# A change to a kernel

A Trainium2 kernel in Tile. Each change is traced through the code before it is run; then its result is given, and at the end why.

## The inputs

From the reference program:

~~~python
D_MODEL = 2048
BATCH = 1
SEQ = 256
DEPTH = 2
HEAD_DIM = 128
N_HEADS = D_MODEL // HEAD_DIM
N_HEADS_FOX = N_HEADS // 2
N_HEADS_DIL = N_HEADS - N_HEADS_FOX
DILATED_PATTERNS = ((128, 1), (512, 4), (2048, 16))
N_HEADS_NSA = N_HEADS
N_KV_NSA = 4
CMP_BLOCK = 32
CMP_STRIDE = 16
SLC_BLOCK = 64
N_SELECT = 16
WINDOW_NSA = 512
Q_BLOCK = 128
NSA_Q_BLOCK = 32
ROPE_THETA = 500000.0
ROPE_DIM = HEAD_DIM // 4
D_FF = 4 * D_MODEL
EPS = 1e-6
NEG = -1e30
FORCED_SCORE = 1e9
SCALE = HEAD_DIM ** -0.5
N_EVEN = (DEPTH + 1) // 2
N_ODD = DEPTH // 2
FOX_W = N_HEADS_FOX * HEAD_DIM
DIL_W = N_HEADS_DIL * HEAD_DIM
EVEN_IN = 4 * FOX_W + N_HEADS_FOX + 3 * DIL_W
Q_NSA_W = N_HEADS_NSA * HEAD_DIM
KV_NSA_W = N_KV_NSA * HEAD_DIM
ODD_IN = Q_NSA_W + 6 * KV_NSA_W + 3 * N_HEADS_NSA
kernel_name = 'hybrid_fox_dilated_nsa_trunk'
_drawn_inputs = setup_inputs
def setup_inputs(seed: int = 0) -> dict:
    key = jax.random.key(seed)
    keys = iter(jax.random.split(key, 40))
    def nrm(shape, scale):
        return jax.random.normal(next(keys), shape, jnp.float32) * scale
    def gain(shape):
        return 1.0 + 0.02 * jax.random.normal(next(keys), shape, jnp.float32)
    D = D_MODEL
    return {
        'x': nrm((BATCH, SEQ, D), 1.0),
        'ln_mix_g': gain((DEPTH, D)),
        'ln_mlp_g': gain((DEPTH, D)),
        'w_mlp_up': nrm((DEPTH, D, D_FF), D ** -0.5),
        'w_mlp_down': nrm((DEPTH, D_FF, D), D_FF ** -0.5),
        'even_w_in': nrm((N_EVEN, D, EVEN_IN), D ** -0.5),
        'even_b_f': nrm((N_EVEN, N_HEADS_FOX), 0.1),
        'even_w_out': nrm((N_EVEN, FOX_W + DIL_W, D), (FOX_W + DIL_W) ** -0.5),
        'even_g_q_fox': gain((N_EVEN, HEAD_DIM)),
        'even_g_k_fox': gain((N_EVEN, HEAD_DIM)),
        'even_g_q_dil': gain((N_EVEN, HEAD_DIM)),
        'even_g_k_dil': gain((N_EVEN, HEAD_DIM)),
        'odd_w_in': nrm((N_ODD, D, ODD_IN), D ** -0.5),
        'odd_w_out': nrm((N_ODD, Q_NSA_W, D), Q_NSA_W ** -0.5),
        'odd_phi_k_pe': nrm((N_ODD, CMP_BLOCK, HEAD_DIM), 0.1),
        'odd_phi_k_w1': nrm((N_ODD, CMP_BLOCK * HEAD_DIM, HEAD_DIM), (CMP_BLOCK * HEAD_DIM) ** -0.5),
        'odd_phi_k_w2': nrm((N_ODD, HEAD_DIM, HEAD_DIM), HEAD_DIM ** -0.5),
        'odd_phi_v_pe': nrm((N_ODD, CMP_BLOCK, HEAD_DIM), 0.1),
        'odd_phi_v_w1': nrm((N_ODD, CMP_BLOCK * HEAD_DIM, HEAD_DIM), (CMP_BLOCK * HEAD_DIM) ** -0.5),
        'odd_phi_v_w2': nrm((N_ODD, HEAD_DIM, HEAD_DIM), HEAD_DIM ** -0.5),
        'odd_g_q': gain((N_ODD, HEAD_DIM)),
        'odd_g_kc': gain((N_ODD, HEAD_DIM)),
        'odd_g_ks': gain((N_ODD, HEAD_DIM)),
        'odd_g_kw': gain((N_ODD, HEAD_DIM)),
    }
def setup_inputs(seed=0):
    import zlib
    import numpy as np
    out = dict(_drawn_inputs(seed))
    spreads = {}
    factors = {'ln_mix_g': 5.054,
     'even_b_f': 4.992,
     'even_g_q_fox': 8.0,
     'even_g_k_fox': 8.0,
     'even_g_q_dil': 8.0,
     'even_g_k_dil': 8.0,
     'odd_phi_k_pe': 8.0,
     'odd_phi_v_pe': 7.899,
     'odd_g_q': 8.0,
     'odd_g_kc': 8.0,
     'odd_g_ks': 8.0,
     'odd_g_kw': 8.0}
    for name, (base, spread) in spreads.items():
        noise = np.random.default_rng([zlib.crc32(name.encode()), seed]).standard_normal(out[name].shape)
        drawn = base * np.exp(spread * noise) if base else spread * noise
        out[name] = jnp.asarray(drawn.astype(out[name].dtype))
    for name, factor in factors.items():
        out[name] = (out[name] * factor).astype(out[name].dtype)
    return out
~~~

## The kernel

This version passes the check below. Parts that the changes do not touch are left out, as marked.

~~~python
import math
from contextlib import ExitStack
import numpy as np
import concourse.bass as bass
import concourse.tile as tile
from concourse import mybir
from concourse._compat import with_exitstack
F32 = mybir.dt.float32
F32R = mybir.dt.float32r
AF = mybir.ActivationFunctionType
ALU = mybir.AluOpType
AX = mybir.AxisListType
S = 256
D = 2048
DFF = 8192
HD = 128
KT = D // 128
NT = KT // 2
ROOM = 2
NB = D // 512
EPS = 1e-6
NEG = -1e30
SCALE = HD ** -0.5
NCMP = 15
ROPE = 32
FOX_W = 1024
class Layout:
    def __init__(self, items):
        self.at, n = {}, 0
        for name, w in items:
            self.at[name] = (n, w)
            n += w
        self.width = n
    def __call__(self, t, name):
        a, w = self.at[name]
        return t[:, a:a + w]
ROPED = ("qd", "kd", "oq", "oks", "okw", "okc")
VEC = Layout(
# ... lines 39 to 41 left out
ROWS = Layout([("row_" + n, ROPE) for n in ROPED] + [("swp_" + n, ROPE) for n in ROPED])
CON = Layout([("mask", 384), ("lc", 384), ("mc", 2 * NCMP), ("m01", 2 * NCMP)])
ROT = Layout([("cos", 2 * ROPE), ("sin", 2 * ROPE), ("cosc", ROPE), ("sinc", ROPE), ("triu", 256)])
def constants():
    c = {CON: np.zeros((128, CON.width), np.float32), ROT: np.zeros((128, ROT.width), np.float32)}
    def put(name, a):
        for lay in c:
            if name in lay.at:
                at, w = lay.at[name]
                c[lay][:a.shape[0], at:at + w] = a
    inv = (1.0 / (np.float32(500000.0) ** (np.arange(0, ROPE, 2, dtype=np.float32) / np.float32(ROPE)))).astype(np.float32)
    def tables(pos):
        ang = pos.astype(np.float32)[:, None] * inv
        cs, sn = np.cos(ang).astype(np.float32), np.sin(ang).astype(np.float32)
        return np.concatenate([cs, cs], 1), np.concatenate([-sn, sn], 1)
# ... lines 57 to 59 left out
    a, b = tables(np.tile(np.arange(NCMP) * 16 + 31, 4))
# ... lines 61 to 66 left out
    def lc(dist):
        n = ((dist >= 0) & (dist <= 128)).astype(int)
        n += (dist >= 0) & (dist % 4 == 0) & (dist // 4 <= 128)
        n += (dist >= 0) & (dist % 16 == 0) & (dist // 16 <= 128)
        return np.where(n > 0, np.log(np.maximum(n, 1)), NEG).astype(np.float32)
# ... lines 72 to 78 left out
class Task:
    def __init__(self, gen):
        self.gen, self.ready, self.when, self.kind, self.done = gen, 0, None, None, False
class Background:
    APART = {"s": 4, "t": 3, "o": 5, "d": 3}
    def __init__(self):
        self.tasks, self.t, self.last = [], 0, {}
    def spawn(self, gen, delay=2):
        task = Task(gen)
        task.ready = self.t + delay
        self.tasks.append(task)
        return task
    def step(self, task):
        try:
            wait = next(task.gen)
            wait, task.kind = wait if isinstance(wait, tuple) else (wait, None)
            task.ready, task.when = (self.t, wait) if callable(wait) else (self.t + wait, None)
        except StopIteration:
            task.done = True
            self.tasks.remove(task)
    def slot(self, room=1):
        self.t += 1
        for task in sorted(self.tasks, key=lambda x: x.ready):
            k = task.kind
            if (room and task.ready <= self.t and (task.when is None or task.when())
                    and (k is None or self.last.get(k, -99) + self.APART[k] <= self.t)):
                if k:
                    self.last[k] = self.t
                self.step(task)
                room -= 1
    def need(self, *tasks):
        while any(not x.done for x in tasks):
            self.slot()
@with_exitstack
def trunk_kernel(ctx: ExitStack, tc: tile.TileContext, x, w_up, w_down, even_w_in, even_w_out,
                 odd_w_in, odd_w_out, k_w1, k_w2, v_w1, v_w2, vec, rows, con, rot_in, ident_in, out):
    nc = tc.nc
    pool = ctx.enter_context(tc.tile_pool(name="sb", bufs=1))
    psum = ctx.enter_context(tc.tile_pool(name="ps", bufs=1, space=bass.MemoryType.PSUM))
    ctx.enter_context(tc.manual_schedule())
    def sb(name, shape, dt=F32):
        return pool.tile(shape, dt, name=name)
    bank = [psum.tile([128, 512], F32, name=f"bank{i}") for i in range(8)]
# ... lines 122 to 127 left out
    NRAW, NHL = 3, 4
# ... lines 129 to 131 left out
    T = [sb(f"t{i}", [128, 1024]) for i in range(10)]
    SQ = [sb(f"sq{i}", [128, 512]) for i in range(2)]
    NHT = 8
    WARM = 2
    SM = [sb(f"sm{i}", [128, 384]) for i in range(NHT)]
# ... lines 137 to 145 left out
    def load_x(a, b):
        nc.sync.dma_start(xs[:, :, a * 128:b * 128], xv[:, :, a * 128:b * 128])
    def load_tables():
        nc.scalar.dma_start(T[8][:, :ROWS.width], rows)
        nc.scalar.dma_start(T[9][:, :ROT.width], rot_in)
        nc.scalar.dma_start(cons, con)
# ... lines 152 to 159 left out
    def chunk(pieces):
        chunks.append(pieces)
        return len(chunks) - 1
    def weight_chunk(w, k0, nk, segs):
        width = sum(n for _, n in segs)
        pieces, at = [], 0
        for c0, n in segs:
            src = w[k0 * 128:(k0 + nk) * 128, c0:c0 + n].rearrange("(k p) c -> p k c", p=128)
            pieces.append((nk, width, at, n, src))
            at += n
        return chunk(pieces)
    X_WITH = {(0, 0): (0, 2), (0, 1): (2, 4), (1, 0): (4, 8), (2, 0): (8, 12), (2, 1): (12, 16)}
    def load(c):
        r = raw[c % NRAW]
        for k0 in range(2 if c <= 2 else 1):
            if (c, k0) in X_WITH:
                load_x(*X_WITH[c, k0])
            for nk, width, at, n, src in chunks[c]:
                dst = r[:, :nk * width].rearrange("p (k c) -> p k c", k=nk)[:, :, at:at + n]
                ks = slice(k0, k0 + 1) if c <= 2 else slice(0, nk)
                nc.sync.dma_start(dst[:, ks], src[:, ks])
    def split(u):
        c, off, cols, gen, _ = units[u]
        r = raw[c % NRAW][:, off:off + cols]
        h, lo = wh[u % NHL][:, :cols], wl[u % NHL][:, :cols]
        for i in (range(0, cols, 512) if u == 0 else (None,)):
            at = slice(i, i + 512) if u == 0 else slice(0, cols)
            nc.scalar.activation(h[:, at], r[:, at], AF.Copy)
            if u:
                yield
            nc.vector.tensor_tensor(lo[:, at], r[:, at], h[:, at], ALU.subtract)
        left[c] -= 1
    left = []
    def run():
# ... lines 194 to 197 left out
        def loads():
            nonlocal loaded
            while loaded < len(chunks) and (loaded < NRAW or left[loaded - NRAW] == 0):
                load(loaded)
                loaded += 1
        def ahead(u):
            return split(u) if u < len(units) and units[u][4] else iter(())
        loads()
        first = norms[0].tasks[0]
        for u in range(NHL - 1):
            if not first.done:
                bg.step(first)
            for _ in ahead(u):
                pass
            loads()
        load_tables()
        for u, (c, _, _, gen, is_split) in enumerate(units):
            rest = ahead(u + NHL - 1)
            next(rest, None)
            for _ in gen(u):
                bg.slot(2 if u < NT else ROOM)
                next(rest, None)
            for _ in rest:
                pass
            if not is_split:
                left[c] -= 1
            loads()
    def a_units(w, segs, lhs, kts, evac, banks, pre=None, nk=4):
# ... lines 226 to 228 left out
        for i0 in range(0, len(kts), nk):
            group = kts[i0:i0 + nk]
            assert group == list(range(group[0], group[0] + nk))
            ci = weight_chunk(w, group[0], nk, segs)
            step = per if ci else 1
            for j0 in range(0, nk, step):
                ks = group[j0:j0 + step]
                def gen(u, ks=ks, per=step, first=(i0 + j0 == 0), last=(i0 + j0 + step >= len(kts))):
# ... lines 237 to 243 left out
                    if first or last:
                        for hf in range(2):
                            o = bks[hf]
                            for n, k in enumerate(ks):
                                st = first and n == 0
                                nc.tensor.matmul(o, lhs(k, 0, hf), h[:, n], start=st, stop=False)
                                nc.tensor.matmul(o, lhs(k, 0, hf), lo[:, n], start=False, stop=False)
                                nc.tensor.matmul(o, lhs(k, 1, hf), h[:, n], start=False,
                                                 stop=last and n == len(ks) - 1)
                                if n < len(ks) - 1:
                                    yield
                            if last:
                                evac(hf, o)
                            yield
                    else:
                        for n, k in enumerate(ks):
                            for i, (part, w_) in enumerate(((0, h), (0, lo), (1, h))):
                                for hf in range(2):
                                    nc.tensor.matmul(bks[hf], lhs(k, part, hf), w_[:, n], start=False, stop=False)
                                    if 2 * i + hf in (2, 5):
                                        yield
                units.append((ci, j0 * width, step * width, gen, True))
    def wide_units(w, segs, lhs, evac, banks, pre):
        for i0 in range(0, KT, 2):
            ci = weight_chunk(w, i0, 2, segs)
            for k in (i0, i0 + 1):
                def gen(u, k=k):
                    pre([k])
                    h, lo = wh[u % NHL], wl[u % NHL]
                    for cb in range(2):
                        at = slice(cb * 512, cb * 512 + 512)
                        for hf in range(2):
                            o = banks[2 * cb + hf]
                            nc.tensor.matmul(o, lhs(k, 0, hf), h[:, at], start=k == 0, stop=False)
                            nc.tensor.matmul(o, lhs(k, 0, hf), lo[:, at], start=False, stop=False)
                            nc.tensor.matmul(o, lhs(k, 1, hf), h[:, at], start=False, stop=k == KT - 1)
                            if k == KT - 1:
                                evac(cb, hf, o)
                            yield
                units.append((ci, (k - i0) * 1024, 1024, gen, True))
    def t_units(w, c0, m, rhs, evac, pre):
        ci = weight_chunk(w, 0, KT, [(c0, m)])
        def gen(u):
# ... lines 287 to 290 left out
            for k in range(KT):
                nc.tensor.matmul(o, h[:, k], rhs(k), start=k == 0, stop=False)
                nc.tensor.matmul(o[:, :S], lo[:, k], rhs(k)[:, :S], start=False, stop=k == KT - 1)
                if k % 4 == 3 and k < KT - 1:
                    yield
            a, b = T[8][:m, 0:S], T[8][:m, S:2 * S]
            nc.scalar.activation(a, o[:, S:], AF.Copy)
            nc.vector.tensor_tensor(b, o[:, :S], a, ALU.add)
            def turn():
                t = rotate("tp", bank[3:5])
                for hf in range(2):
                    nc.tensor.transpose(t[:, hf * m:(hf + 1) * m], b[:, hf * 128:(hf + 1) * 128], ident[:m, :m])
                for hf in range(2):
                    evac(hf, t[:, hf * m:(hf + 1) * m])
                yield 2
# ... lines 306 to 308 left out
    turned = []
    def blocks(dst, src):
        nc.vector.transpose(dst.rearrange("p (q j i) -> p q j i", q=4, j=4), src.rearrange("p (j q i) -> p q j i", j=4, q=4))
    def across(dst, src, a):
        for q in range(4):
            nc.sync.dma_start(dst[32 * q:32 * q + 32].rearrange("i (s a c) -> i s a c", a=4, c=128)[:, :, a],
                              src[32 * a:32 * a + 32].rearrange("i (s q c) -> i s q c", q=4, c=128)[:, :, q])
    class Norm:
        def __init__(self, name, gain):
            self.gain = gain
            self.ss = sb("ss_" + name, [128, 2, NB])
            self.r = sb("r_" + name, [128, 6])
            self.r2 = sb("r2_" + name, [128, 2])
            self.tasks = {}
            self.rtask = None
        def square(self, n, hf):
            nc.scalar.activation(SQ[hf], xs[:, hf, n * 512:(n + 1) * 512], AF.Square,
                                 accum_out=self.ss[:, hf, n:n + 1])
        def stats(self):
            r = self.r
            nc.vector.tensor_reduce(r[:, 2:4], self.ss, AX.X, ALU.add)
            nc.vector.tensor_scalar(r[:, 2:4], r[:, 2:4], 1.0 / D, EPS, op0=ALU.mult, op1=ALU.add)
            nc.gpsimd.tensor_tensor(r[:, 0:2], r[:, 2:4], nhalf[:, 0:2], ALU.pow)
            nc.vector.tensor_scalar(r[:, 2:4], r[:, 0:2], HD ** -0.5, None, op0=ALU.mult)
            nc.vector.tensor_scalar(r[:, 4:6], r[:, 0:2], -1.0, None, op0=ALU.mult)
            nc.vector.tensor_tensor(self.r2, r[:, 0:2], r[:, 0:2], ALU.mult)
        def transpose(self, n, banks):
            for m in range(2):
                b = banks[m]
                for i in range(2):
                    for hf in range(2):
                        k = 4 * n + 2 * m + i
                        nc.tensor.transpose(b[:, i * S + hf * 128:i * S + hf * 128 + 128],
                                            xs[:, hf, k * 128:(k + 1) * 128], ident)
                for i in range(2):
                    k = 4 * n + 2 * m + i
                    g = self.gain[:, k:k + 1]
                    nc.scalar.activation(xT[:, k, 0], b[:, i * S:(i + 1) * S], AF.Copy, scale=g)
                    nc.vector.scalar_tensor_tensor(xT[:, k, 1], b[:, i * S:(i + 1) * S], g, xT[:, k, 0],
                                                   op0=ALU.mult, op1=ALU.subtract)
                yield 2
        def rows(self):
            if not self.rtask.done:
                bg.need(self.rtask)
            return self.r
        def start(self, n, banks, delay):
            self.tasks[n] = bg.spawn(self.transpose(n, banks), delay)
# ... lines 356 to 365 left out
                if j < 4:
                    x_, g, h, lo = self.tile_parts(d, n, j)
                    nc.scalar.activation(h, x_, AF.Copy, scale=g)
                if j:
                    x_, g, h, lo = self.tile_parts(d, n, j - 1)
                    nc.vector.scalar_tensor_tensor(lo, x_, g, h, op0=ALU.mult, op1=ALU.subtract)
                yield 1
        def tile_parts(self, d, n, j):
            k = 4 * n + j
            return (d.rearrange("p (s j t) -> p j s t", s=8, j=4)[:, j], self.gain[:, k:k + 1],
                    *(xT[:, k, part].rearrange("p (s t) -> p s t", s=8) for part in range(2)))
        def put(self, n, turned_, banks):
            if n < turned_:
                self.tasks[n] = bg.spawn(self.turn(n), 2)
            else:
                self.start(n, banks, 4)
        def need(self, ks):
            for n in {k // 4 for k in ks}:
                bg.need(self.tasks[n])
    norms = [Norm("a0", v_("gmix0")), Norm("m0", v_("gmlp0")), Norm("a1", v_("gmix1")), Norm("m1", v_("gmlp1"))]
    def xl(k, part, hf):
        return xT[:, k, part, hf * 128:(hf + 1) * 128]
    def xr(k):
        return xT[:, k].rearrange("p a t -> p (a t)")
    rot = {"main": 0, "tp": 0, "s": 0, "sq": 0}
    def rotate(name, of):
        rot[name] += 1
        return of[(rot[name] - 1) % len(of)]
    owner = {}
    class Prep:
        def __init__(self, norm, src, dst, col, rope, free=None, late=0):
            self.late = late
            self.norm, self.src, self.dst, self.col, self.rope = norm, src, dst, col, rope
            self.ms = rotate_stat()
            self.free, self.task = free, None
        def evac(self, hf, ps):
            r = self.norm.rows()
            if hf == 0 and self.src.name in owner:
                bg.need(owner[self.src.name])
            q = self.src[:, hf * 512:(hf + 1) * 512]
            sq = SQ[hf]
            nc.scalar.activation(q, ps, AF.Copy, scale=r[:, hf:hf + 1])
            nc.scalar.activation(sq, ps, AF.Square, scale=r[:, 2 + hf:3 + hf])
            nc.vector.tensor_reduce(self.ms[:, hf * 4:hf * 4 + 4], sq.rearrange("p (h d) -> p h d", h=4), AX.X, ALU.add)
            if hf == 1:
                self.task = owner[self.src.name] = bg.spawn(self.rest(), 2 + self.late)
        def rest(self):
            ms = self.ms
            nc.vector.tensor_scalar(ms, ms, EPS, None, op0=ALU.add)
            nc.gpsimd.tensor_tensor(ms, ms, nhalf, ALU.pow)
            yield 4, "d"
            for hf in range(2):
                q = self.src[:, hf * 512:(hf + 1) * 512].rearrange("p (h d) -> p h d", h=4)
                f = ms[:, hf * 4:hf * 4 + 4, None].to_broadcast([128, 4, HD])
                nc.vector.tensor_tensor(q, q, f, ALU.mult)
                if self.rope is not None:
                    rope(q, self.rope[0][:, hf], self.rope[1][:, hf], 128)
                if hf == 0:
                    yield 3, "d"
            yield 4
            yield (self.free or (lambda: True))
            yield from self.turn()
        def turn(self):
            for hf in range(2):
                blocks(self.dst[:, hf * 512:(hf + 1) * 512], self.src[:, hf * 512:(hf + 1) * 512])
            yield 2
            for a in range(4):
                across(self.src, self.dst, a)
                yield 3
            yield 8
            nc.scalar.activation(self.dst.rearrange("p (j s t) -> p j s t", j=4, s=8),
                                 self.src.rearrange("p (s j t) -> p j s t", s=8, j=4), AF.Copy,
                                 **({} if self.col is None else {"scale": self.col}))
            yield 2
    class Gate(Prep):
        def __init__(self, norm, src, dst):
            super().__init__(norm, src, dst, None, None)
        def evac(self, hf, ps):
            r = self.norm.rows()
            if hf == 0 and self.src.name in owner:
                bg.need(owner[self.src.name])
            nc.scalar.activation(self.src[:, hf * 512:(hf + 1) * 512], ps, AF.Exp, scale=r[:, 4 + hf:5 + hf])
            if hf == 1:
                self.task = owner[self.src.name] = bg.spawn(self.rest(), 2)
        def rest(self):
            for hf in range(2):
                q = self.src[:, hf * 512:(hf + 1) * 512]
                nc.vector.tensor_scalar(q, q, 1.0, 3.0e38, op0=ALU.add, op1=ALU.min)
                for i in range(0, 512, 128):
                    nc.vector.reciprocal(q[:, i:i + 128], q[:, i:i + 128])
                    yield 2, "d"
            yield 4
            yield from self.turn()
    msn = [0]
    MS = [sb(f"ms{i}", [128, 8]) for i in range(4)]
    def rotate_stat():
        msn[0] += 1
        return MS[(msn[0] - 1) % 4]
    def rope(q, ct, st, rows):
        nh = q.shape[1]
        a, b = ab[0][:rows, :nh], ab[1][:rows, :nh]
        cb = ct[:rows, None, :].to_broadcast([rows, nh, ROPE])
        nc.vector.tensor_tensor(a, q[:, :, :ROPE], cb, ALU.mult)
        for i in range(2):
            sb_ = st[:rows, None, i * 16:i * 16 + 16].to_broadcast([rows, nh, 16])
            nc.vector.tensor_tensor(b[:, :, i * 16:i * 16 + 16], q[:, :, 16 - i * 16:32 - i * 16], sb_, ALU.mult)
        nc.vector.tensor_tensor(q[:, :, :ROPE], a, b, ALU.add)
    rt, cols = {}, {}
    def tables():
        cs_, rw = T[9], T[8]
        for n in ROPED[:5]:
            rt[n] = (sb("rc_" + n, [128, 2, ROPE]), sb("rs_" + n, [128, 2, ROPE]))
            for t, base, g in zip(rt[n], ("cos", "sin"), ("row_", "swp_")):
                nc.vector.tensor_tensor(t, ROT(cs_, base).rearrange("p (h d) -> p h d", h=2),
                                        ROWS(rw, g + n)[:, None, :].to_broadcast([128, 2, ROPE]), ALU.mult)
        rt["okc"] = (sb("rc_okc", [128, 1, ROPE]), sb("rs_okc", [128, 1, ROPE]))
        nc.vector.tensor_tensor(rt["okc"][0][:, 0], ROT(cs_, "cosc"), ROWS(rw, "row_okc"), ALU.mult)
        nc.vector.tensor_tensor(rt["okc"][1][:, 0], ROT(cs_, "sinc"), ROWS(rw, "swp_okc"), ALU.mult)
        cc = sb("colsc", [128, 4])
        nc.vector.scalar_tensor_tensor(cc[:, 0:1], v_("gqf"), SCALE, v_("gkf"), op0=ALU.mult, op1=ALU.mult)
        nc.vector.tensor_scalar(cc[:, 1:2], v_("col_qd"), SCALE, None, op0=ALU.mult)
        nc.vector.tensor_scalar(cc[:, 2:3], v_("col_oq"), SCALE, None, op0=ALU.mult)
        nc.vector.tensor_copy(triu, ROT(cs_, "triu"))
        cols.update(fox=cc[:, 0:1], qd=cc[:, 1:2], oq=cc[:, 2:3],
                    kd=v_("col_kd"), oks=v_("col_oks"), okw=v_("col_okw"), okc=v_("col_okc"))
    free_ht = list(range(NHT))
    def scores(s, qT, kT, bias=None):
        nc.tensor.matmul(s[:, 0:128], qT[:, 0:128], kT[:, 0:128], start=True, stop=bias is None)
        if bias is not None:
            for p in range(2):
                nc.tensor.matmul(s[:, 0:128], bias(0, p), triu[:, 0:128], start=False, stop=p == 1)
        nc.tensor.matmul(s[:, 128:384], qT[:, 128:256], kT, start=True, stop=bias is None, skip_group_check=True)
        if bias is not None:
            for p in range(2):
                nc.tensor.matmul(s[:, 128:384], bias(0, p), triu, start=False, stop=False, skip_group_check=True)
            for p in range(2):
                nc.tensor.matmul(s[:, 256:384], bias(1, p), triu[:, 0:128], start=False, stop=p == 1, skip_group_check=True)
    def softmax(s, mask, sm, st, gate=None):
        for hf, (a, b) in enumerate(((0, 128), (128, 384))):
            nc.vector.tensor_tensor_reduce(sm[:, a:b], s[:, a:b], mask[:, a:b], -1.0, 3.0e38, ALU.add, ALU.min,
                                           st[:, hf:hf + 1])
            nc.scalar.activation(sm[:, a:b], sm[:, a:b], AF.Exp, bias=st[:, hf:hf + 1], scale=-1.0,
                                 accum_out=st[:, 2 + hf:3 + hf])
        yield 2
        nc.vector.reciprocal(st[:, 4:6], st[:, 2:4])
        if gate is not None:
            nc.vector.tensor_tensor(st[:, 4:6], st[:, 4:6], gate, ALU.mult)
        for hf, (a, b) in enumerate(((0, 128), (128, 384))):
            nc.vector.tensor_scalar(sm[:, a:b], sm[:, a:b], st[:, 4 + hf:5 + hf], None, op0=ALU.mult)
    def transposed(sm, pt):
        b = rotate("tp", bank[3:5])
        for i in range(3):
            nc.tensor.transpose(b[:, i * 128:(i + 1) * 128], sm[:, i * 128:(i + 1) * 128], ident)
        nc.scalar.activation(pt, b[:, :384], AF.Copy)
    def values(o, v, h, pt, first, last):
        nc.tensor.matmul(o, v[:, h * 128:(h + 1) * 128], pt[:, 0:256], start=first, stop=False)
        nc.tensor.matmul(o[:, 128:256], v[:, 512 + h * 128:512 + (h + 1) * 128], pt[:, 256:384], start=False, stop=last)
    def parts(head, ps, gate=None):
        if gate is not None:
            t = SQ[head % 2][:, 0:S]
            nc.vector.tensor_tensor(t, ps, gate, ALU.mult)
            ps = t
        nc.scalar.activation(big[:, head, 0], ps, AF.Copy)
        yield 1
        nc.vector.tensor_tensor(big[:, head, 1], ps, big[:, head, 0], ALU.subtract)
    heads = {}
    n0 = norms[0]
    def start0():
        for n in range(NB):
            n0.start(n, (bank[4 + 2 * (n % 2)], bank[5 + 2 * (n % 2)]), max(0, 14 * n - 10))
        def rest():
            for n in range(NB):
                for hf in range(2):
                    n0.square(n, hf)
                yield 8
            n0.stats()
            yield 2
            tables()
        n0.rtask = bg.spawn(rest(), 16)
    start0()
    main3 = lambda: (rotate("main", bank[0:3]), rotate("main", bank[0:3]))
    nlf = [sb(f"nlf{p}", [128, 2, 8], F32R) for p in range(2)]
    def evac_fa(hf, ps):
        z = stat[hf]
        nc.vector.scalar_tensor_tensor(z[:, 0:8], ps, n0.r[:, hf:hf + 1], v_("bf"), op0=ALU.mult, op1=ALU.add)
        nc.vector.tensor_scalar(z[:, 8:16], z[:, 0:8], -1.0, None, op0=ALU.mult)
        nc.vector.tensor_tensor(z[:, 8:16], z[:, 8:16], z[:, 0:8], ALU.min)
        nc.vector.tensor_scalar(z[:, 0:8], z[:, 0:8], 0.0, None, op0=ALU.min)
        nc.scalar.activation(z[:, 8:16], z[:, 8:16], AF.Exp)
        nc.scalar.activation(z[:, 8:16], z[:, 8:16], AF.Ln, bias=1.0)
        nc.vector.tensor_tensor(z[:, 0:8], z[:, 8:16], z[:, 0:8], ALU.subtract)
        nc.vector.tensor_copy(nlf[0][:, hf], z[:, 0:8])
        nc.vector.tensor_tensor(nlf[1][:, hf], z[:, 0:8], nlf[0][:, hf], ALU.subtract)
    def in_proj(segs, evac, norm, nk=4):
        return a_units(W, segs, xl, list(range(KT)), evac, main3, norm.need, nk=nk)
    def plain(norm, dst, then=None):
        def evac(hf, ps):
            nc.scalar.activation(dst[:, hf * 512:(hf + 1) * 512], ps, AF.Copy, scale=norm.rows()[:, hf:hf + 1])
            if hf == 1 and then:
                then()
        return evac
    def even_head(kind, i, head, qT, kT, v, preps, gate):
        yield (lambda: all(p.task and p.task.done for p in preps) and turned[0].done and free_ht), "s"
        t = free_ht.pop(0)
        s = rotate("s", bank[5:7])
        if kind == "fox":
            scores(s, qT, kT, lambda tt, p: nlf[p][:, tt, head:head + 1].to_broadcast([128, 128]))
        else:
            scores(s, qT, kT)
        yield from softmax(s, c_("mask") if kind == "fox" else c_("lc"), SM[t], stat[t])
        yield 6, "t"
        transposed(SM[t], SM[t])
        yield 7
        yield (lambda: gate is None or gate and gate[0].task and gate[0].task.done), "o"
        o = bank[7][:, (head % 2) * 256:(head % 2) * 256 + 256]
        values(o, v, i, SM[t], True, True)
        yield from parts(head, o, gate and gate[0].dst[:, i * S:(i + 1) * S])
        free_ht.append(t)
    W = even_w_in
    qs = [T[0], T[1]]
    nblk = 0
    for kind, base, h0 in (("fox", 0, 0), ("dil", 4 * FOX_W + 8, 8)):
        for blk in range(2):
            qT, kT, v = (T[2], T[3], T[6]) if nblk % 2 == 0 else (T[4], T[5], T[7])
            nblk += 1
            preps, evacs = [], []
            for j, (dst, nm) in enumerate(((qT, "q"), (kT, "k"))):
                def evac(hf, ps, j=j, dst=dst, nm=nm, preps=preps, kind=kind, blk=blk):
                    if hf == 0:
                        n0.rows()
                        if kind == "dil":
                            bg.need(*[heads[blk * 4 + i] for i in range(4)])
                        if kind == "fox":
                            p = Prep(n0, qs[j], dst, cols["fox"] if nm == "q" else None, None, late=14 if j and blk == 0 else 0)
                        else:
                            p = Prep(n0, qs[j], dst, cols[nm + "d"], rt[nm + "d"])
                        preps.append(p)
                    preps[j].evac(hf, ps)
                evacs.append(evac)
                if nblk > 1:
                    in_proj([(base + j * FOX_W + blk * 512, 512)], evac, n0)
            if nblk == 1:
                wide_units(W, [(0, 512), (FOX_W, 512)], xl, lambda cb, hf, ps, evacs=evacs: evacs[cb](hf, ps), bank[0:4], n0.need)
            if nblk == 1:
                t_units(W, 4 * FOX_W, 8, xr, evac_fa, n0.need)
            gate = [] if kind == "fox" else None
            def then(kind=kind, blk=blk, h0=h0, qT=qT, kT=kT, v=v, preps=preps, gate=gate):
                for i in range(4):
                    head = h0 + blk * 4 + i
                    heads[head] = bg.spawn(even_head(kind, i, head, qT[:, i * S:(i + 1) * S], kT[:, i * S:(i + 1) * S], v, preps, gate), 1 + i)
            in_proj([(base + 2 * FOX_W + blk * 512, 512)], plain(n0, v, then), n0)
            if kind == "fox":
                def gate_evac(hf, ps, blk=blk, gate=gate):
                    if hf == 0:
                        gate.append(Gate(n0, qs[1], T[8 + blk]))
                    gate[0].evac(hf, ps)
                in_proj([(3 * FOX_W + blk * 512, 512)], gate_evac, n0)
    def out_proj(w, ready, norm, passes, turned_):
        def bl(k, part, hf):
            return big[:, k, part, hf * 128:(hf + 1) * 128]
        for first, last in passes:
            for n in range(NB):
                def evac(hf, ps, n=n, last=last):
                    xd = xs[:, hf, n * 512:(n + 1) * 512]
                    nc.vector.tensor_tensor(xd, ps, xd, ALU.add)
                    if last < KT:
                        return
                    norm.square(n, hf)
                    if hf == 1:
                        norm.put(n, turned_, (bank[4 + 2 * (n % 2)], bank[5 + 2 * (n % 2)]))
                        if n == NB - 1:
                            norm.rtask = bg.spawn(stats(norm), 4)
                a_units(w, [(n * 512, 512)], bl, list(range(first, last)), evac, main3, ready)
    def stats(norm):
        norm.stats()
        yield 2
    def mlp(layer, norm, nxt):
        up, down = w_up[layer], w_down[layer]
        NBLK = DFF // 1024
        def hid(b):
            return big[:, (b % 2) * 8:(b % 2) * 8 + 8]
        def up_units(b):
            for g in range(2):
                def evac(hf, ps, g=g):
# ... lines 650 to 653 left out
                    def rest():
                        for a in range(4):
                            across(d, turned_, a)
                            yield 2
                        yield 20
                        nc.vector.scalar_tensor_tensor(d, d, 0.0, d, op0=ALU.max, op1=ALU.mult)
                        yield 2
                        q = d.rearrange("p (s j t) -> p j s t", s=8, j=4)
                        h, lo = (hid(b)[:, 4 * g:4 * g + 4, part].rearrange("p j (s t) -> p j s t", s=8) for part in range(2))
                        nc.scalar.activation(h, q, AF.Copy)
                        nc.vector.tensor_tensor(lo, q, h, ALU.subtract)
                        yield 1
                    if hf == 1:
                        heads["hid", b, g] = bg.spawn(rest(), 1)
                a_units(up, [(b * 1024 + g * 512, 512)], xl, list(range(KT)), evac,
                        lambda g=g: (bank[4 + 2 * g], bank[5 + 2 * g]), norm.need)
        def down_units(b):
            for n in range(NB):
                bks = (bank[2 * n], bank[2 * n + 1])
                def evac(hf, ps, n=n):
                    if n == 0 and hf == 0 and b == 0:
                        bg.need(norm.rtask)
                    xd = xs[:, hf, n * 512:(n + 1) * 512]
                    nc.vector.scalar_tensor_tensor(xd, ps, norm.r2[:, hf:hf + 1], xd, op0=ALU.mult, op1=ALU.add)
                    if b < NBLK - 1:
                        return
                    if nxt is not None:
                        nxt.square(n, hf)
                        if hf == 1:
                            m = 2 * ((n + 3) % 4)
                            nxt.put(n, 3, (bank[m], bank[m + 1]))
                            if n == NB - 1:
                                nxt.rtask = bg.spawn(stats(nxt), 4)
                    else:
                        nc.sync.dma_start(out[hf * 128:(hf + 1) * 128, n * 512:(n + 1) * 512], xd)
                a_units(down, [(n * 512, 512)],
                        lambda k, part, hf: hid(b)[:, k - 8 * b, part, hf * 128:(hf + 1) * 128],
                        list(range(8 * b, 8 * b + 8)), evac, lambda bks=bks: bks,
                        lambda ks: bg.need(*[heads["hid", b, g] for g in range(2)]))
        for b in range(NBLK):
# ... lines 694 to 697 left out
    def even_ready(ks):
        for k in ks:
            bg.need(heads[k])
# ... lines 701 to 703 left out
    W = odd_w_in
    Q_W, KV_W = 2048, 512
# ... lines 706 to 711 left out
    XA, XB = T[6], T[7]
# ... lines 713 to 720 left out
    def evac_gt(hf, ps):
        g = gates[:, hf]
        nc.scalar.activation(g, ps, AF.Exp, scale=n1.r[:, 4 + hf:5 + hf])
        nc.vector.tensor_scalar(g, g, 1.0, 3.0e38, op0=ALU.add, op1=ALU.min)
        nc.vector.reciprocal(g, g)
    comp, tok = {}, {}
    def compress_in(kind, src):
        pe = v_("pe" + kind)
        for m in range(2):
            b = rotate("tp", bank[3:5])
            for i in range(2):
                for hf in range(2):
                    g = 2 * m + i
                    nc.tensor.transpose(b[:, i * S + hf * 128:i * S + hf * 128 + 128],
                                        src[:, hf * 512 + g * 128:hf * 512 + (g + 1) * 128], ident)
            bv = b.rearrange("p (n l) -> p n l", l=16)
            for dst, at in ((XA, 0), (XB, 16)):
                nc.vector.tensor_tensor(dst[:, m * 512:(m + 1) * 512].rearrange("p (n l) -> p n l", l=16), bv,
                                        pe[:, None, at:at + 16].to_broadcast([128, 32, 16]), ALU.add)
            yield 2
    def phi_units(kind, w1):
        state = {}
        for half in range(2):
            ci = chunk([(16, 128, 0, 128, w1[half * 2048:(half + 1) * 2048].rearrange("(k p) c -> p k c", p=128))])
            def gen(u, half=half, ci=ci):
# ... lines 746 to 749 left out
                X = (XA, XB)[half].rearrange("p (g n l) -> p g n l", g=4, l=16)
                r = raw[ci % NRAW].rearrange("p (k c) -> p k c", c=128)
                for i in range(16):
                    nc.tensor.matmul(o, r[:, i], X[:, :, half:half + NCMP, i], start=half == 0 and i == 0,
                                     stop=half == 1 and i == 15)
                    if i % 8 == 7 and i < 15:
                        yield
                if half == 1:
                    comp[kind] = bg.spawn(compress_out(kind, o), 0)
                yield
            units.append((ci, 0, 2048, gen, False))
    def compress_out(kind, ps):
        tmp = T[8] if kind == "k" else T[7][:, 512:1024]
        u, p, th = tmp[:, 0:60], tmp[:, 64:124], tmp[:, 128:188]
        nc.scalar.activation(u, ps, AF.Copy)
        nc.vector.tensor_tensor(p, u, u, ALU.mult)
        nc.vector.tensor_scalar(p, p, 0.044715, 1.0, op0=ALU.mult, op1=ALU.add)
        nc.vector.tensor_tensor(p, p, u, ALU.mult)
        nc.scalar.activation(th, p, AF.Tanh, scale=math.sqrt(2.0 / math.pi))
        nc.vector.scalar_tensor_tensor(th, th, 1.0, u, op0=ALU.add, op1=ALU.mult)
        g = gel[kind]
        nc.vector.tensor_scalar(g.rearrange("p g n -> p (g n)"), th, 0.5, None, op0=ALU.mult)
# ... lines 772 to 789 left out
        nc.tensor.matmul(b[:60, :128], g.rearrange("p g n -> p (g n)"), w2["k"], start=True, stop=True)
        kn = tmp[:60, 256:384]
        sc = tmp[:60, 384:512]
        st = cst[0][:60]
        nc.scalar.activation(kn, b[:60, :128], AF.Copy)
        nc.scalar.activation(sc, b[:60, :128], AF.Square, scale=HD ** -0.5, accum_out=st[:, 0:1])
        nc.vector.tensor_scalar(st[:, 0:1], st[:, 0:1], EPS, None, op0=ALU.add)
        nc.gpsimd.tensor_tensor(st[:, 1:2], st[:, 0:1], nhalf[:60, 0:1], ALU.pow)
        nc.vector.tensor_scalar(kn, kn, st[:, 1:2], None, op0=ALU.mult)
        rope(kn[:, None, :], rt["okc"][0][:, 0], rt["okc"][1][:, 0], 60)
        yield 12, "t"
        b = rotate("tp", bank[3:5])
        nc.tensor.transpose(b[:, 0:60], kn, ident[:60, :60])
        nc.scalar.activation(kcT.rearrange("p g n -> p (g n)"), b[:, 0:60], AF.Copy, scale=cols["okc"])
    def odd_comp(g, qT, prep):
        yield (lambda: prep[0].task and prep[0].task.done and comp["k"].done and comp["v"].done and turned[1].done), "s"
        b = rotate("s", bank[5:7])[:, 0:128].rearrange("p (f h n) -> p f h n", f=2, h=4)
        c, st = cs, cst[g % 2]
        for hf in range(2):
            for h in range(4):
                nc.tensor.matmul(b[:, hf, h, 0:NCMP], qT[:, h * S + hf * 128:h * S + (hf + 1) * 128], kcT[:, g],
                                 start=True, stop=True, skip_group_check=True)
        cv = c[:, :, :, 0:NCMP]
        def bc(name):
            return c_(name).rearrange("p (f n) -> p f n", f=2)[:, :, None, :].to_broadcast([128, 2, 4, NCMP])
        def per(at):
            return st[:, at:at + 8].rearrange("p (f h) -> p f h", f=2)
        nc.vector.tensor_tensor(cv, b[:, :, :, 0:NCMP], bc("mc"), ALU.add)
        nc.vector.tensor_reduce(per(0), cv, AX.X, ALU.max)
        nc.vector.tensor_tensor(cv, cv, per(0)[:, :, :, None].to_broadcast([128, 2, 4, NCMP]), ALU.subtract)
        nc.scalar.activation(cv, cv, AF.Exp)
        nc.vector.tensor_tensor(cv, cv, bc("m01"), ALU.mult)
        nc.vector.tensor_reduce(per(0), cv, AX.X, ALU.add)
        nc.vector.tensor_scalar(st[:, 0:8], st[:, 0:8], 1e-30, None, op0=ALU.max)
        nc.vector.reciprocal(st[:, 0:8], st[:, 0:8])
        gt = gates.rearrange("p f (h b) -> p f h b", b=3)[:, :, 4 * g:4 * g + 4, 0]
        nc.vector.tensor_tensor(per(0), per(0), gt, ALU.mult)
        nc.vector.tensor_tensor(cv, cv, per(0)[:, :, :, None].to_broadcast([128, 2, 4, NCMP]), ALU.mult)
        yield 10, "t"
        t = rotate("tp", bank[3:5])
        for hf in range(2):
            nc.tensor.transpose(t[:, hf * 128:(hf + 1) * 128], c[:, hf].rearrange("p h n -> p (h n)"), ident)
        nc.scalar.activation(pcT[g % 2], t[:, :S], AF.Copy)
        yield 4
    def odd_head(g, i, qT, prep, ctask):
        head = 4 * g + i
        yield (lambda: prep[0].task and prep[0].task.done and kprep["s"].task.done and kprep["w"].task.done
               and len(free_ht) > 1), "s"
        ts_ = [free_ht.pop(0), free_ht.pop(0)]
        gt = gates.rearrange("p f (h b) -> p f h b", b=3)
        for br, kT in enumerate((ksT, kwT)):
            if br:
                yield 2, "s"
            s = rotate("s", bank[5:7])
            scores(s, qT[:, i * S:(i + 1) * S], kT[:, g * S:(g + 1) * S])
            yield from softmax(s, c_("mask"), SM[ts_[br]], stat[ts_[br]], gt[:, :, head, 1 + br])
        for br in range(2):
            yield 4, "t"
            transposed(SM[ts_[br]], SM[ts_[br]])
        yield 5
        yield (lambda: ctask.done and vdone), "o"
        o = bank[7][:, (head % 2) * 256:(head % 2) * 256 + 256]
        nc.tensor.matmul(o, vcz[g // 2][:, g % 2, i], pcT[g % 2], start=True, stop=False)
        values(o, vs, g, SM[ts_[0]], False, False)
        values(o, vw, g, SM[ts_[1]], False, True)
        yield from parts(head, o)
        free_ht.extend(ts_)
    kprep = {}
    def comp_block(kind, c0):
        src = qs[0 if kind == "k" else 1]
        def then():
            tok[kind] = bg.spawn(compress_in(kind, src), 2)
        in_proj([(c0, 512)], plain(n1, src, then), n1)
    comp_block("k", Q_W)
    t_units(W, Q_W + 6 * KV_W, 48, xr, evac_gt, n1.need)
    phi_units("k", k_w1)
    comp_block("v", Q_W + KV_W)
    def k_block(which, c0, dst, nm):
        def evac(hf, ps):
            if hf == 0:
                kprep[which] = Prep(n1, qs[which == "w"], dst, cols[nm], rt[nm])
            kprep[which].evac(hf, ps)
        in_proj([(c0, 512)], evac, n1)
# ... lines 873 to 875 left out
    def q_block(g):
        prep = []
        def evac(hf, ps):
            qT = qTs[g % 2]
            if hf == 0:
                prep.append(Prep(n1, qs[g % 2], qT, cols["oq"], rt["oq"],
                                 (lambda: all(heads[("o", 4 * (g - 2) + i)].done for i in range(4))) if g >= 2 else
                                 (lambda: comp["v"].done)))
            prep[0].evac(hf, ps)
            if hf == 1:
                ct = bg.spawn(odd_comp(g, qT, prep), 2)
                for i in range(4):
                    heads[("o", 4 * g + i)] = bg.spawn(odd_head(g, i, qT, prep, ct), 2 + i)
# ... lines 889 to 896 left out
    def odd_ready(ks):
        for k in ks:
            bg.need(heads[("o", k)])
# ... lines 900 to 902 left out
def packed_vectors(i):
    v = {VEC: np.zeros((128, VEC.width), np.float32), ROWS: np.zeros((128, ROWS.width), np.float32)}
    def put(name, a):
        lay = VEC if name in VEC.at else ROWS
        at, w = lay.at[name]
        v[lay][:, at:at + w] = a
# ... lines 909 to 922 left out
def kernel(**inputs):
# ... lines 924 to 937 left out
    }
    nc = _bacc.Bacc("TRN2", target_bir_lowering=False, num_devices=1)
    args = [nc.dram_tensor(f"in_{n}", a.shape, _mybir.dt.from_np(a.dtype), kind="ExternalInput").ap()
            for n, a in arrays.items()]
    args.append(nc.dram_tensor("out_x", (S, D), F32, kind="ExternalOutput").ap())
# ... lines 943 to 947 left out
~~~

## The check

Each version is built for the chip and then run in the instruction-level simulator with its race detector on. The run must end, and the outputs must be finite and agree with the reference within bounds. A version can fail by a data race, a semaphore race, a deadlock, NaN or inf, wrong values, a read of memory that it has not written, or a refusal by the build. The simulator fills memory that was never written with NaN and refuses most reads of bytes that still belong to an earlier tile. Tile gives a tile its slot at its first write; tiles of one tag take their slots in the order in which the code first writes them, while other ready work may be reordered; a deadlock over slots is found when the kernel is built.

## Change 1, to the kernel above

~~~diff
--- before.py
+++ after.py
@@ -393,8 +393,8 @@
         return of[(rot[name] - 1) % len(of)]
     owner = {}
     class Prep:
-        def __init__(self, norm, src, dst, col, rope, free=None, late=0):
-            self.late = late
+        def __init__(self, norm, src, dst, col, rope, free=None, paired=False, late=0):
+            self.paired, self.late = paired, late
             self.norm, self.src, self.dst, self.col, self.rope = norm, src, dst, col, rope
             self.ms = rotate_stat()
             self.free, self.task = free, None
@@ -406,11 +406,17 @@
             sq = SQ[hf]
             nc.scalar.activation(q, ps, AF.Copy, scale=r[:, hf:hf + 1])
             nc.scalar.activation(sq, ps, AF.Square, scale=r[:, 2 + hf:3 + hf])
-            nc.vector.tensor_reduce(self.ms[:, hf * 4:hf * 4 + 4], sq.rearrange("p (h d) -> p h d", h=4), AX.X, ALU.add)
+            if self.paired:
+                self.sums(hf)
             if hf == 1:
                 self.task = owner[self.src.name] = bg.spawn(self.rest(), 2 + self.late)
+        def sums(self, hf):
+            nc.vector.tensor_reduce(self.ms[:, hf * 4:hf * 4 + 4], SQ[hf].rearrange("p (h d) -> p h d", h=4), AX.X, ALU.add)
         def rest(self):
             ms = self.ms
+            if not self.paired:
+                for hf in range(2):
+                    self.sums(hf)
             nc.vector.tensor_scalar(ms, ms, EPS, None, op0=ALU.add)
             nc.gpsimd.tensor_tensor(ms, ms, nhalf, ALU.pow)
             yield 4, "d"
@@ -501,16 +507,19 @@
             for p in range(2):
                 nc.tensor.matmul(s[:, 256:384], bias(1, p), triu[:, 0:128], start=False, stop=p == 1, skip_group_check=True)
     def softmax(s, mask, sm, st, gate=None):
-        for hf, (a, b) in enumerate(((0, 128), (128, 384))):
+        halves = list(enumerate(((0, 128), (128, 384))))
+        for hf, (a, b) in halves:
             nc.vector.tensor_tensor_reduce(sm[:, a:b], s[:, a:b], mask[:, a:b], -1.0, 3.0e38, ALU.add, ALU.min,
                                            st[:, hf:hf + 1])
+        yield 1
+        for hf, (a, b) in halves:
             nc.scalar.activation(sm[:, a:b], sm[:, a:b], AF.Exp, bias=st[:, hf:hf + 1], scale=-1.0,
                                  accum_out=st[:, 2 + hf:3 + hf])
         yield 2
         nc.vector.reciprocal(st[:, 4:6], st[:, 2:4])
         if gate is not None:
             nc.vector.tensor_tensor(st[:, 4:6], st[:, 4:6], gate, ALU.mult)
-        for hf, (a, b) in enumerate(((0, 128), (128, 384))):
+        for hf, (a, b) in halves:
             nc.vector.tensor_scalar(sm[:, a:b], sm[:, a:b], st[:, 4 + hf:5 + hf], None, op0=ALU.mult)
     def transposed(sm, pt):
         b = rotate("tp", bank[3:5])
@@ -596,7 +605,7 @@
                         if kind == "dil":
                             bg.need(*[heads[blk * 4 + i] for i in range(4)])
                         if kind == "fox":
-                            p = Prep(n0, qs[j], dst, cols["fox"] if nm == "q" else None, None, late=14 if j and blk == 0 else 0)
+                            p = Prep(n0, qs[j], dst, cols["fox"] if nm == "q" else None, None, paired=blk == 0, late=14 * j * (1 - blk))
                         else:
                             p = Prep(n0, qs[j], dst, cols[nm + "d"], rt[nm + "d"])
                         preps.append(p)
@@ -817,7 +826,9 @@
         nc.vector.tensor_tensor(cv, b[:, :, :, 0:NCMP], bc("mc"), ALU.add)
         nc.vector.tensor_reduce(per(0), cv, AX.X, ALU.max)
         nc.vector.tensor_tensor(cv, cv, per(0)[:, :, :, None].to_broadcast([128, 2, 4, NCMP]), ALU.subtract)
+        yield 1
         nc.scalar.activation(cv, cv, AF.Exp)
+        yield 1
         nc.vector.tensor_tensor(cv, cv, bc("m01"), ALU.mult)
         nc.vector.tensor_reduce(per(0), cv, AX.X, ALU.add)
         nc.vector.tensor_scalar(st[:, 0:8], st[:, 0:8], 1e-30, None, op0=ALU.max)
@@ -825,7 +836,7 @@
         gt = gates.rearrange("p f (h b) -> p f h b", b=3)[:, :, 4 * g:4 * g + 4, 0]
         nc.vector.tensor_tensor(per(0), per(0), gt, ALU.mult)
         nc.vector.tensor_tensor(cv, cv, per(0)[:, :, :, None].to_broadcast([128, 2, 4, NCMP]), ALU.mult)
-        yield 10, "t"
+        yield 7, "t"
         t = rotate("tp", bank[3:5])
         for hf in range(2):
             nc.tensor.transpose(t[:, hf * 128:(hf + 1) * 128], c[:, hf].rearrange("p h n -> p (h n)"), ident)
~~~

### Trace

**Step 1. The hunks in order.**
- `Prep.__init__` gains `paired=False` before `late`. The only positional sixth argument printed is `free`, in `q_block`.
- `Prep.evac` runs the `tensor_reduce` of `SQ[hf]` into `self.ms` at once only if `paired`. Otherwise `rest` calls `sums(0)` and `sums(1)`.
- `softmax` gains `yield 1` between its Vector pass and its Exp. It touches `sm`, `st` and a score bank (`bank[5:7]`).
- The fox Prep gets `paired=blk == 0, late=14 * j * (1 - blk)`.
- `odd_comp` gains two `yield 1`, and `yield 10, "t"` becomes `yield 7, "t"`. It touches `cs`, `cst[g % 2]` and `bank[3:5]`.

**Step 2. Arguments.** `late` is 14 for j=1, blk=0 and 0 otherwise, as in `14 if j and blk == 0 else 0`. `Gate` calls `super().__init__(norm, src, dst, None, None)`, and its own `evac` and `rest` never read `paired`. The `q_block` call passes `free` sixth after `norm`, still ahead of `paired`. No argument is displaced.

**Step 3. softmax.** Does anything overwrite `s`, `sm` or `st` in the added gap? `s` is last read by `tensor_tensor_reduce`, before the new yield, so a later rotation of banks 5 and 6 loses nothing. `sm` and `st` are `SM[t]` and `stat[t]`, held by `free_ht.pop(0)` and returned only after `parts`. `evac_fa` writes `stat[0]` and `stat[1]`, but heads wait on `turned[0].done` first. Each half's bias column is written in the earlier step. This closes.

**Step 4. odd_comp.** `cs` is one buffer for all g. The first write and the transposes were at least 10 slots apart; now they are 1+1+7 = 9 apart. The holding interval does not grow on paper, and `cst[g % 2]` alternates. The "t" tag still spaces uses of banks 3 and 4. The added yields cut the chain only between whole instructions. Nothing fails here.

**Step 5. Who writes SQ between Square and the moved reduce?** The writers are `Norm.square`, `Prep.evac`, and `parts`:
`t = SQ[head % 2][:, 0:S]` / `nc.vector.tensor_tensor(t, ps, gate, ALU.mult)`.
`parts` takes that branch only for gated heads, the fox ones. Formerly the reduce followed the Square inside one `evac` call with no yield, so no task could intervene. Now, for an unpaired Prep, SQ must survive from `evac(0)` through a yield to `evac(1)`, and then to the spawned `rest`, ready 2 slots later. `owner` protects `self.src`, not SQ.

**Step 6. Norm.square and neighbouring Preps.** The first norm's squares end before `n0.rows()` returns. Even and odd out-projections call their readiness function on heads, whose Preps are done. Consecutive Preps are a whole projection apart, while `rest` starts after 2 slots. The wide pair, whose q and k evacuations come close together, is `paired`. These close; `parts` remains.

**Step 7. Slot arithmetic for fox blk 1.** The value of `per` sits in an omitted part of `a_units`; with 1024-column halves it is 2 for width 512. That assumption only fixes the numbers below. A unit then has 4 yields in each branch, and a projection 8 units, or 32 slots.

Let t0 be `bg.t` at the blk 0 gate's `evac(1)`. The gate unit's final yield gives slot t0+1. The q projection takes t0+2 to t0+33, and the k projection t0+34 to t0+65. In the last k unit, `evac(0)` happens at t0+62 and `evac(1)` at t0+64. `rest` is ready at t0+66. SQ[0] must therefore hold squares through slots 63 to 66, and SQ[1] through 65 and 66.

**Step 8. When the blk 0 heads reach parts.** They wait on `gate[0].task.done`. The Gate's `rest` starts at t0+2, with reciprocals at +2, +4, then every 3 slots under "d": +7, +10, +13, +16, +19, +22. It resumes at +25 for `yield 4`, then +29 blocks, +31, +34, +37, +40 for `across`, +43 for `yield 8`, +51 activation, +53 done.

The heads have older `ready` values, so they are tried before the gate finishes in slot 53. With "o" spaced 5 apart, they run at +54, +59, +64 and +69.

**Step 9. Collision.** Head 2 at t0+64 writes `SQ[0][:, 0:256]`, between the k Prep's Square at t0+62 and `sums(0)` at t0+66. Does `bg.need(owner[self.src.name])` close it? For k, src is `qs[1]`, owned by the gate; it waits for the gate task, done at +53, and not for the heads. Does `bg.need(*[heads...])` close it? It sits under `kind == "dil"`, so fox blk 1 has no such wait.

**Step 10. Tolerance of the count.** If contention delays the heads by d slots, head 2 hits for d = 0 to 2, head 1 hits SQ[1] for 6 and 7, and head 0 hits SQ[0] for 9 to 12. The q Prep's window (t0+30 to t0+34) precedes the gate's end and is clear. The same geometry returns in dil blk 0: its wait covers heads 0 to 3, while heads 4 to 7 are in `parts` after the blk 1 gate. There are two chances.

**Step 11. Is it a race or bad data?** The intervening Vector write is emitted before the reduce, and Tile orders accesses in that traced order. The reduce therefore reads initialised, ordered, but foreign bytes.

**Step 12. What the foreign data does.** Squares are nonnegative; `ps * gate` is signed attention output, dims on partitions and tokens along the columns. `sums` adds 128 of these per entry, so many of the 256 affected sums should be negative. `rest` adds only EPS = 1e-6, then `nc.gpsimd.tensor_tensor(ms, ms, nhalf, ALU.pow)` takes what the name and the norm's use indicate is power -0.5. A negative base gives NaN, which multiplies k and reaches the scores of heads 4 and 5. The Trainium skill does not say how this pow treats a negative base; NaN is the arithmetic result.

**Step 13. Forecast.** The yields and the renamed argument hold. The leading fault is SQ overwritten by a gated head before the deferred reduce, first met in fox blk 1's k Prep. Its exact slot rests on the omitted `per` and on contention. NaN from the root of a negative sum is expected ahead of a merely wrong finite value.

Verdict before the run: it produces NaN or inf (chance of passing: 17 in 100).

### Result

The version produced NaN or inf.

~~~text
NonfiniteError: ms0_139 has 16640 nan elements, 25.390625%
~~~

## Trying a fix

Steps 9 and 12 found it. `ms0` is fox blk 1's k Prep; 65536 is its broadcast `f`, 128 x 4 x 128, and 16640 is 130 entries x 128, about half the 256 sums. Giving `parts` the head's own `SM[t]`, free after `values`, keeps the reduce deferred.

~~~diff
--- before.py
+++ after.py
@@ -530,7 +530,6 @@
         nc.tensor.matmul(o, v[:, h * 128:(h + 1) * 128], pt[:, 0:256], start=first, stop=False)
         nc.tensor.matmul(o[:, 128:256], v[:, 512 + h * 128:512 + (h + 1) * 128], pt[:, 256:384], start=False, stop=last)
-    def parts(head, ps, gate=None):
+    def parts(head, ps, gate=None, t=None):
         if gate is not None:
-            t = SQ[head % 2][:, 0:S]
             nc.vector.tensor_tensor(t, ps, gate, ALU.mult)
             ps = t
@@ -589,5 +588,5 @@
         o = bank[7][:, (head % 2) * 256:(head % 2) * 256 + 256]
         values(o, v, i, SM[t], True, True)
-        yield from parts(head, o, gate and gate[0].dst[:, i * S:(i + 1) * S])
+        yield from parts(head, o, gate and gate[0].dst[:, i * S:(i + 1) * S], SM[t][:, 0:S])
         free_ht.append(t)
     W = even_w_in
~~~

No head writes SQ any more, so both deferred windows, fox blk 1 and dil blk 0, keep their squares. `SM[t]` stays with the head until `free_ht.append(t)`, after the last read; its new write follows the matmuls that read it, and no space or slot is added. The remaining risk is another SQ writer in a left-out line, or a deferred `rest` delayed until the next Prep's Square, which would be many slots later. Passing is likely. Chance of passing: 90 in 100.

The patched version passed the check.

The run confirms that no NaN remains once `parts` writes the head's own `SM[t]`; it does not show which head wrote SQ, and the patched version was not run on a chip. It cures the fault and keeps the deferred `sums`. Its cost is that the gated product now waits for the matmuls reading the same head's `SM[t]`, which the read of `ps` already requires.

## Why change 1 failed

The rule comes from the code: accesses keep their traced order, so a tile whose read moves into a later task is safe only if a wait, or the order in which the code emits the accesses, keeps every other writer out of the gap. `owner` covers `self.src`, not SQ. Before the change the Square and the reduce stood in one `evac` step with no yield between them, so no task could write SQ there.

A chip would read the same foreign bytes and compute wrong keys; whether its pow gives NaN is not run.

The trace in hindsight. The cause and the mechanism were right; steps 5 to 9 decided it, with step 12 giving the NaN. Two phrases are false. The first is step 2's "sixth after `norm`"; `free` is the sixth counting `norm`, the fifth after it. The second is step 13's "renamed argument": the diff renames none; it adds `paired` before `late` and rewrites the expression passed as `late`. The slot numbers of steps 7 to 10 recount correctly but rest on the left-out `per`; the definition of `nhalf` was also left out. The result settles step 12's doubt for the simulator: its pow gives NaN on negative sums. The tile's name points to blk 1's k Prep and sets aside step 10's dil blk 0, whose q takes `MS[2]` and whose k takes `MS[3]`. Which head wrote stays open. The patched version no longer writes SQ in `parts`, and no second fault showed.

To carry over. When a change moves a read of a shared scratch tile from the step that wrote it into a later spawned task, list every other writer of that tile and check that a wait, or the order in which the code emits the accesses, keeps each one out of the new gap.
